# A change to a kernel

A Trainium2 kernel in Tile. Each change is traced through the code before it is run; then its result is given, and at the end why.

## The inputs

From the reference program:

~~~python
D_MODEL = 2048
BATCH = 1
SEQ = 256
DEPTH = 2
DEC_BATCH = 8
DEC_SEQ = 1
PAST_LEN = 2048
PAGE_SIZE = 128
N_MIXERS = 2
N_CONV_LAYERS = (DEPTH + 1) // N_MIXERS
N_HGRN_LAYERS = DEPTH // N_MIXERS
D_CONV = D_MODEL
CONV_WIDTH = 31
HGRN_EXPAND = 128
HGRN_HEADS = D_MODEL // HGRN_EXPAND
HGRN_DK = HGRN_EXPAND
HGRN_DV = D_MODEL // HGRN_HEADS
CHUNK = 64
D_FF = 5632
FFN_WIDTH = 3
EPS = 1e-6
kernel_name = "hybrid_conformer_hgrn2_convffn_step"
_drawn_inputs = setup_inputs
def setup_inputs(seed: int = 0) -> dict:
    key = jax.random.key(seed)
    ks = jax.random.split(key, 32)
    def nrm(k, shape, scale):
        return jax.random.normal(k, shape, dtype=jnp.float32) * scale
    D = D_MODEL
    return {
        'x_prompt': nrm(ks[0], (BATCH, SEQ, D), 1.0),
        'x_sample': nrm(ks[1], (DEC_BATCH, DEC_SEQ, D), 1.0),
        'state_conv': nrm(ks[2], (N_CONV_LAYERS, DEC_BATCH, CONV_WIDTH - 1, D_CONV), 0.5),
        'state_hgrn': nrm(ks[3], (N_HGRN_LAYERS, DEC_BATCH, HGRN_HEADS, HGRN_DK, HGRN_DV), 0.3),
        'state_ffn': nrm(ks[4], (DEPTH, DEC_BATCH, FFN_WIDTH - 1, 2 * D_FF), 1.0),
        'norm_mix': 1.0 + nrm(ks[5], (DEPTH, D), 0.02),
        'norm_ffn': 1.0 + nrm(ks[6], (DEPTH, D), 0.02),
        'norm_final': 1.0 + nrm(ks[7], (D,), 0.02),
        'conv_w_pw1': nrm(ks[8], (N_CONV_LAYERS, D, 2 * D_CONV), D ** -0.5),
        'conv_b_pw1': nrm(ks[9], (N_CONV_LAYERS, 2 * D_CONV), 0.02),
        'conv_w_dw': nrm(ks[10], (N_CONV_LAYERS, CONV_WIDTH, D_CONV), CONV_WIDTH ** -0.5),
        'conv_b_dw': nrm(ks[11], (N_CONV_LAYERS, D_CONV), 0.02),
        'conv_ln_g': 1.0 + nrm(ks[12], (N_CONV_LAYERS, D_CONV), 0.02),
        'conv_ln_b': nrm(ks[13], (N_CONV_LAYERS, D_CONV), 0.02),
        'conv_w_pw2': nrm(ks[14], (N_CONV_LAYERS, D_CONV, D), D_CONV ** -0.5),
        'conv_b_pw2': nrm(ks[15], (N_CONV_LAYERS, D), 0.02),
        'hgrn_w_q': nrm(ks[16], (N_HGRN_LAYERS, D, HGRN_HEADS * HGRN_DK), D ** -0.5),
        'hgrn_w_f': nrm(ks[17], (N_HGRN_LAYERS, D, HGRN_HEADS * HGRN_DK), D ** -0.5),
        'hgrn_w_i': nrm(ks[18], (N_HGRN_LAYERS, D, HGRN_HEADS * HGRN_DV), D ** -0.5),
        'hgrn_w_g': nrm(ks[19], (N_HGRN_LAYERS, D, D), D ** -0.5),
        'hgrn_w_o': nrm(ks[20], (N_HGRN_LAYERS, D, D), D ** -0.5),
        'hgrn_lb_raw': nrm(ks[21], (N_HGRN_LAYERS, HGRN_HEADS * HGRN_DK), 1.0),
        'hgrn_norm_g': 1.0 + nrm(ks[22], (N_HGRN_LAYERS, D), 0.02),
        'ffn_w_up': nrm(ks[23], (DEPTH, D, 2 * D_FF), D ** -0.5),
        'ffn_w_dw': nrm(ks[24], (DEPTH, FFN_WIDTH, 2 * D_FF), FFN_WIDTH ** -0.5),
        'ffn_b_dw': nrm(ks[25], (DEPTH, 2 * D_FF), 0.02),
        'ffn_w_down': nrm(ks[26], (DEPTH, D_FF, D), D_FF ** -0.5),
    }
def setup_inputs(seed=0):
    import zlib
    import numpy as np
    out = dict(_drawn_inputs(seed))
    spreads = {}
    factors = {'norm_final': 7.904,
     'conv_ln_g': 3.535,
     'conv_ln_b': 3.67,
     'hgrn_norm_g': 22.235,
     'ffn_b_dw': 2.981,
     'norm_ffn': 2.761,
     'conv_b_pw2': 4.614}
    for name, (base, spread) in spreads.items():
        noise = np.random.default_rng([zlib.crc32(name.encode()), seed]).standard_normal(out[name].shape)
        drawn = base * np.exp(spread * noise) if base else spread * noise
        out[name] = __import__('jax').numpy.asarray(drawn.astype(out[name].dtype))
    for name, factor in factors.items():
        out[name] = (out[name] * factor).astype(out[name].dtype)
    return out
~~~

## The kernel

This version passes the check below. Parts that the changes do not touch are left out, as marked.

~~~python
from contextlib import ExitStack
from itertools import zip_longest
import concourse.bass as bass
import concourse.tile as tile
from concourse import mybir
from concourse._compat import with_exitstack
F32 = mybir.dt.float32
F32R = mybir.dt.float32r
I32 = mybir.dt.int32
AF = mybir.ActivationFunctionType
ALU = mybir.AluOpType
AX = mybir.AxisListType
PSUM = bass.MemoryType.PSUM
DRAM = bass.MemoryType.DRAM
P = 128
D = 2048
KT = D // P
SEQ = 256
NB = 8
T = SEQ + NB
CW = 31
HEADS = 16
DFF = 5632
FT = DFF // P
CHUNKS = 4
FC = FT // CHUNKS
EPS = 1e-6
LV = [0, 1, 2, 4, 8, 16, 32]
_FIELDS = [
    ("norm_mix", 2 * KT), ("lb_raw", KT), ("b_pw1", 2 * KT), ("b_dw", KT), ("ln_g", KT), ("ln_b", KT), ("b_pw2", KT),
    ("norm_ffn", 2 * KT), ("norm_final", KT), ("hgrn_g", KT), ("w_dw", KT * CW),
    ("ffn_w", 2 * 2 * FT * 3), ("ffn_b", 2 * 2 * FT),
]
COL, NPAR = {}, 0
# ... lines 35 to 44 stand in the diff
HGRN, _g = [], 0
for _h in range(HEADS):
    HGRN += [("hf", _h), ("hq", _h), ("hi", _h)]
    if _h in GATE_AFTER:
        HGRN.append(("hg", _g))
        _g += 1
HGRN += [("hg", _h) for _h in range(_g, HEADS)]
# ... lines 52 to 63 stand in the diff
    x = [xall[:, k, :] for k in range(KT)]
    par = cp.tile([P, NPAR], F32, tag="par", name="par")
    cst = cp.tile([P, P + len(LV) * 64], F32, tag="cst", name="cst")
    ones = cp.tile([P, P], F32, tag="ones", name="ones")
    vec.memset(ones, 1.0)
    near = COL["w_dw"]
    nc.sync.dma_start(par[:, :near], a["par"][:, :near])
    ident = cst[:, :P]
    def pcol(name, i):
        c = COL[name] + i
        return par[:, c : c + 1]
    order = []
    for i in range(KT):
        order += [("pw1", i), ("pw1", KT + i)]
    order += [("pw2", i) for i in range(KT)]
    def ffn_order(layer):
        ups = [[(f"up{layer}", j) for f in range(c * FC, c * FC + FC) for j in (f, FT + f)] for c in range(CHUNKS)]
        dns = [[(f"dn{layer}", c * KT + n) for n in range(KT)] for c in range(CHUNKS)]
        seq = ups[0]
        for c in range(1, CHUNKS):
            seq = seq + ups[c] + dns[c - 1]
        return seq + dns[-1]
    order += ffn_order(0)
    order += HGRN
    order += [("ho", i) for i in range(KT)]
    order += ffn_order(1)
    raw, parts = {}, {}
    cnt = dict(load=0, hi=0, lo=0, use=0)
    def depth(key):
        return FC if key[0].startswith("dn") else KT
    def load(between=None):
        if cnt["load"] < len(order):
            key = order[cnt["load"]]
            w = wp.tile([P, KT, P], F32, tag="w", name=f"w_{key[0]}_{key[1]}")
# ... lines 98 to 106 left out
    def split_hi():
        if cnt["hi"] < len(order):
            key = order[cnt["hi"]]
            cnt["hi"] += 1
            if key in NATIVE:
                parts[key] = (raw.pop(key), None)
                return
            kk = depth(key)
            wh = wp.tile([P, KT, P], F32R, tag="wh", name=f"wh_{key[0]}_{key[1]}")
            act.copy(wh[:, :kk, :], raw[key][:, :kk, :])
            parts[key] = (wh, None)
    def split_lo():
        if cnt["lo"] < len(order):
            key = order[cnt["lo"]]
            cnt["lo"] += 1
            if key in NATIVE:
                return
            kk = depth(key)
            wl = wp.tile([P, KT, P], F32R, tag="wl", name=f"wl_{key[0]}_{key[1]}")
            wh = parts[key][0]
            vec.tensor_tensor(out=wl[:, :kk, :], in0=raw.pop(key)[:, :kk, :], in1=wh.bitcast(F32)[:, :kk, :], op=ALU.subtract)
            parts[key] = (wh, wl)
    def upto(what, fn, i):
        while cnt[what] < min(i, len(order)):
            fn()
    todo = [([], [], []) for _ in range(12)]
    def later(slots, fn, last=False, first=False):
        todo[slots][0 if first else 2 if last else 1].append(fn)
    def turn():
        todo.append(([], [], []))
        return todo.pop(0)
    def flush():
        for _ in range(len(todo)):
# ... lines 140 to 142 left out
    def step(pt, ww, k, last, rhs, full):
        wh, wl = ww
        if wl is None:
            pe.matmul(pt[:, :T], wh[:, k, :], full[k], start=(k == 0), stop=last)
# ... lines 147 to 150 left out
        pe.matmul(pt[:, :T], wl[:, k, :], rh, start=False, stop=last)
    def slot(keys, rhs, full=None, ahead=AHEAD):
        upto("hi", split_hi, cnt["use"] + len(keys))
        upto("lo", split_lo, cnt["use"] + len(keys))
        pts = []
        for key in keys:
            assert order[cnt["use"]] == key, (order[cnt["use"]], key)
            cnt["use"] += 1
            pts.append((bank(f"p_{key[0]}_{key[1]}"), parts.pop(key)))
        upto("load", load, cnt["use"] - 1 + LOADS)
        for k in range(depth(keys[0])):
            for pt, ww in pts:
                step(pt, ww, k, k == depth(keys[0]) - 1, rhs, full)
        begin, early, late = turn()
        for fn in begin:
            fn()
        upto("hi", split_hi, cnt["use"] + ahead)
        for fn in early:
            fn()
        upto("lo", split_lo, cnt["use"] + ahead)
        for fn in late:
            fn()
        return [pt for pt, _ in pts]
    def rsqrt_steps(y, v, t):
        yi = y.bitcast(I32)
        yield vec.tensor_scalar(out=yi, in0=v.bitcast(I32), scalar1=1, scalar2=None, op0=ALU.arith_shift_right)
        yield vec.tensor_scalar(out=yi, in0=yi, scalar1=-1.0, scalar2=float(0x5F3759DF), op0=ALU.mult, op1=ALU.add)
        for _ in range(3):
# ... lines 179 to 182 left out
        for _ in rsqrt_steps(y, v, t):
            pass
    class Stats:
# ... lines 186 to 188 left out
        def square(self, src):
            sq = sp.tile([P, T], F32, tag="sq", name=f"sq_{self.name}_{self.n}", bufs=3)
            act.activation(sq, src, AF.Square)
            return sq
        def add(self, sq):
            self.last = sq
            if self.n == KT - 1 and self.apart:
                return
            if self.n == 0:
                self.acc = sp.tile([P, T], F32, tag="acc", name=f"acc_{self.name}")
                self.first = sq
            else:
                vec.tensor_tensor(out=self.acc, in0=self.first if self.n == 1 else self.acc, in1=sq, op=ALU.add)
            self.n += 1
        def finish(self, pt=None):
            if pt is None:
                pt = ps.tile([P, 512], F32, tag="st", name=f"st_{self.name}", bufs=1)
                pe.matmul(pt[:, :T], ones, self.acc, start=True, stop=True)
            v = sp.tile([P, T], F32, tag="nv", name=f"nv_{self.name}")
            t = sp.tile([P, T], F32, tag="nt", name=f"nt_{self.name}")
            vec.tensor_scalar(out=v, in0=pt[:, :T], scalar1=1.0 / D, scalar2=EPS, op0=ALU.mult, op1=ALU.add)
            rsqrt(self.y, v, t)
    def high(k, src, name, scale=None, h=None):
        if h is None:
            h = sp.tile([P, T], F32R, tag=f"h{k}", name=f"h_{name}_{k}")
        if scale is None:
            act.copy(h, src)
        else:
            act.activation(h, src, AF.Identity, scale=scale)
        return h
    def low(k, src, h, name, scale=None, lo=None):
        if lo is None:
            lo = sp.tile([P, T], F32R, tag=f"l{k}", name=f"l_{name}_{k}")
        if scale is None:
            vec.tensor_tensor(out=lo, in0=src, in1=h.bitcast(F32), op=ALU.subtract)
        else:
            vec.scalar_tensor_tensor(out=lo, in0=src, scalar=scale, in1=h.bitcast(F32), op0=ALU.mult, op1=ALU.subtract)
        return h, lo
    def residual(n, pt, st, hl, name, scale, bias=None):
        hold = {}
        def add():
            if bias is None:
                vec.tensor_tensor(out=x[n], in0=x[n], in1=pt[:, :T], op=ALU.add)
            else:
                vec.scalar_tensor_tensor(out=x[n], in0=pt[:, :T], scalar=bias, in1=x[n], op0=ALU.add, op1=ALU.add)
            if st is not None:
                hold["sq"] = st.square(x[n])
            if hl is not None:
                hl.append(high(n, x[n], name, scale(n)))
            elif st is not None:
                act.activation(x[n], x[n], AF.Identity, scale=pcol("norm_final", n))
        def rest():
            if hl is not None:
                hl[n] = low(n, x[n], hl[n], name, scale(n))
            if st is not None:
                st.add(hold["sq"])
        later(0, add)
        later(0, rest, last=True)
    lb = cp.tile([P, KT], F32, tag="lb", name="lb")
    lbc = cp.tile([P, KT], F32, tag="lbc", name="lbc")
    def lower_bounds():
        r = par[:, COL["lb_raw"] : COL["lb_raw"] + KT].unsqueeze(2)
        e = cp.tile([P, KT, 1], F32, tag="e", name="e")
        vec.tensor_reduce(out=lb, in_=r, axis=AX.X, op=ALU.max)
        vec.tensor_tensor(out=e, in0=r, in1=lb.unsqueeze(2), op=ALU.subtract)
        act.activation(e, e, AF.Exp)
        vec.tensor_reduce(out=lb, in_=e, axis=AX.X, op=ALU.add)
        vec.reciprocal(lb, lb)
        vec.tensor_tensor(out=e, in0=e, in1=lb.unsqueeze(2), op=ALU.mult)
        vec.tensor_tensor(out=lb, in0=e[:, :, 0], in1=e[:, :, 0], op=ALU.subtract)
        vec.tensor_scalar(out=lbc, in0=lb, scalar1=-1.0, scalar2=1.0, op0=ALU.mult, op1=ALU.add)
    with ExitStack() as ph:
        gp = ph.enter_context(tc.tile_pool(name="gp", bufs=1))
        cstate = gp.tile([P, KT, CW - 1, NB], F32, tag="cstate", name="cstate")
        lower_bounds()
        load(lambda k: nc.sync.dma_start(xall[:, k : k + 4, :], a["x"][:, k : k + 4, :]))
        upto("load", load, 2)
        nc.sync.dma_start(par[:, near:], a["par"][:, near:])
        upto("load", load, 3)
        nc.sync.dma_start(cstate, a["cs"])
        st = Stats("mix0")
        xr = []
        for k in range(KT):
            sq = st.square(x[k])
            t = sp.tile([P, T], F32, tag=f"h{k}", name=f"xr{k}")
            vec.tensor_scalar(out=t, in0=x[k], scalar1=pcol("norm_mix", k), scalar2=None, op0=ALU.mult)
            st.add(sq)
            xr.append(t)
        csum = gp.tile([P, KT, NB], F32, tag="csum", name="csum")
        ulast = gp.tile([P, KT, CW - 1 + NB], F32, tag="ulast", name="ulast")
        wall = par[:, COL["w_dw"] : COL["w_dw"] + KT * CW].rearrange("p (k j) -> p k j", j=CW)
        def conv_state():
            vec.tensor_tensor(out=cstate, in0=cstate, in1=wall[:, :, : CW - 1].unsqueeze(3).to_broadcast((P, KT, CW - 1, NB)),
                              op=ALU.mult)
# ... lines 283 to 288 stand in the diff
        def summed(i):
            sq = m.pop(("sq", i))
            if i == 0:
                m["d"] = gp.tile([P, T], F32, tag="dsum", name="dsum")
                m["q"] = gp.tile([P, T], F32, tag="qsum", name="qsum")
                vec.tensor_copy(m["d"], c[i])
                vec.tensor_copy(m["q"], sq)
            else:
                vec.tensor_tensor(out=m["d"], in0=m["d"], in1=c[i], op=ALU.add)
                vec.tensor_tensor(out=m["q"], in0=m["q"], in1=sq, op=ALU.add)
        def sigmoid(i, pg):
            sg = m["sg", i] = gp.tile([P, T], F32, tag="sg", name=f"sg{i}", bufs=2)
            if i == 0:
                vec.tensor_tensor(out=sg, in0=pg[:, :T], in1=st.y, op=ALU.mult)
                pg = sg
# ... lines 304 to 361 stand in the diff
                m["s"] = sp.tile([P, T], F32, tag="acc", name="s0")
                vec.tensor_tensor(out=m["s"], in0=c[0], in1=c[1], op=ALU.add)
            elif 1 < i < NM:
                vec.tensor_tensor(out=m["s"], in0=m["s"], in1=ci, op=ALU.add)
            if i == NM - 1:
                later(0, centre, last=True)
            if i > NM:
                summed(i)
        def centre():
            pm = ps.tile([P, 512], F32, tag="st", name="pm0", bufs=1)
            pe.matmul(pm[:, :T], ones, m["s"], start=True, stop=True)
            m["m0"] = gp.tile([P, T], F32, tag="m0", name="m0")
            act.mul(m["m0"], pm[:, :T], 1.0 / (NM * P))
        def catch_up():
            for j in range(NM + 1):
                vec.tensor_tensor(out=c[j], in0=c[j], in1=m["m0"], op=ALU.subtract)
                square(j)
                if j > 0:
                    summed(j - 1)
            summed(NM)
        xg = []
        def normalise():
            st.finish()
            for k in range(KT):
# ... lines 386 to 409 stand in the diff
            if i == NM:
                later(2, catch_up, last=True)
# ... lines 412 to 418 stand in the diff
        p1 = ps.tile([P, 512], F32, tag="st", name="p_mu", bufs=1)
        p2 = bank("p_var")
        for pt, own, last in (p1, m["d"], c[-1]), (p2, m["q"], m["sq", KT - 1]):
            pe.matmul(pt[:, :T], ones, own, start=True, stop=False)
            pe.matmul(pt[:, :T], ones, last, start=False, stop=True)
        act.activation(tmp, p1[:, :T], AF.Square, scale=1.0 / D)
        act.mul(mu, p1[:, :T], 1.0 / D)
        vec.scalar_tensor_tensor(out=var, in0=p2[:, :T], scalar=1.0 / D, in1=tmp, op0=ALU.mult, op1=ALU.subtract)
        vec.tensor_scalar(out=var, in0=var, scalar1=EPS, scalar2=None, op0=ALU.add)
        upto("hi", split_hi, cnt["use"] + 3)
        halves = [tuple(z[:, lo : lo + T // 2] for z in (rl, var, tmp)) for lo in (0, T // 2)]
        for _ in zip(*[rsqrt_steps(*z) for z in halves]):
            pass
        hl = []
        lows = gp.tile([P, KT, T], F32R, tag="cstate", name="lows")
        for i in range(KT):
            vec.tensor_tensor(out=c[i], in0=c[i], in1=mu, op=ALU.subtract)
            vec.tensor_tensor(out=c[i], in0=c[i], in1=rl, op=ALU.mult)
            act.activation(c[i], c[i], AF.Silu, scale=pcol("ln_g", i), bias=pcol("ln_b", i))
            hl.append(high(i, c[i], "ln", h=gp.tile([P, T], F32R, tag=f"xg{i}", name=f"h_ln_{i}")))
            if i == KT // 2:
                upto("lo", split_lo, cnt["use"] + 3)
        def lowers():
            for i in range(KT):
                hl[i] = low(i, c[i], hl[i], "ln", lo=lows[:, i, :])
# ... lines 444 to 446 left out
        for g in [[0, 1]] + [[n] for n in range(2, KT)]:
            pts = slot([("pw2", n) for n in g], hl, c)
            for n, pt in zip(g, pts):
                residual(n, pt, st, nxt, "ffn0", lambda k: pcol("norm_ffn", k), pcol("b_pw2", n))
        flush()
        hl = nxt
    def conv_ffn(layer, hl, rs, scale):
        rstd = rs.y
        with ExitStack() as ph:
            fp = ph.enter_context(tc.tile_pool(name="fp", bufs=2))
            f1 = ph.enter_context(tc.tile_pool(name="f1", bufs=1))
            old = [f1.tile([P, 2 * FT, NB], F32, tag=f"old{r}", name=f"old{layer}_{r}") for r in range(2)]
# ... lines 459 to 465 left out
            def state():
                vec.tensor_tensor(out=pre, in0=old[0], in1=wv[:, :, 0:1].to_broadcast((P, 2 * FT, NB)), op=ALU.mult)
                vec.tensor_tensor(out=old[0], in0=old[1], in1=wv[:, :, 1:2].to_broadcast((P, 2 * FT, NB)), op=ALU.mult)
                vec.tensor_tensor(out=pre, in0=pre, in1=old[0], op=ALU.add)
            later(0, rs.finish, last=True)
            later(0, state, last=True)
            def half(j, which):
                pt, = slot([(f"up{layer}", j)], hl)
                h = fp.tile([P, T], F32, tag="h" + which, name=f"H{layer}_{j}")
                cc = fp.tile([P, T], F32, tag="c" + which, name=f"C{layer}_{j}")
                def evac():
                    vec.tensor_tensor(out=h, in0=pt[:, :T], in1=rstd, op=ALU.mult)
                    act.activation(cc, h, AF.Identity, scale=wv[:, j, 2:3], bias=pcol("ffn_b", layer * 2 * FT + j))
                    act.copy(new[:, j, :], h[:, SEQ - 2 :])
                def conv():
                    for d in (1, 2):
                        vec.scalar_tensor_tensor(out=cc[:, d:SEQ], in0=h[:, : SEQ - d], scalar=wv[:, j, 2 - d : 3 - d],
                                                 in1=cc[:, d:SEQ], op0=ALU.mult, op1=ALU.add)
                    vec.tensor_tensor(out=cc[:, SEQ:], in0=cc[:, SEQ:], in1=pre[:, j, :], op=ALU.add)
# ... lines 485 to 487 left out
            def up(f):
                gh = fp.tile([P, T], F32R, tag="gh", name=f"gh{layer}_{f}", bufs=2 * FC)
                gl = fp.tile([P, T], F32R, tag="gl", name=f"gl{layer}_{f}", bufs=2 * FC)
# ... lines 491 to 493 left out
                def gate():
                    vec.tensor_tensor(out=cu, in0=cg, in1=cu, op=ALU.mult)
                    act.copy(gh, cu)
                later(1, gate)
                later(1, lambda: vec.tensor_tensor(out=gl, in0=cu, in1=gh.bitcast(F32), op=ALU.subtract), last=True)
                return gh, gl
            st = Stats(f"after{layer}", apart=scale is None)
            nxt = None if scale is None else []
            def down(ch, g):
                end = ch == CHUNKS - 1
                for n in range(KT):
                    pt, = slot([(f"dn{layer}", ch * KT + n)], g)
                    residual(n, pt, st if end else None, nxt if end else None, f"after{layer}", scale)
# ... lines 507 to 518 left out
    with ExitStack() as ph:
        hp = ph.enter_context(tc.tile_pool(name="hp", bufs=2))
# ... lines 521 to 523 left out
        later(0, st.finish, last=True)
# ... lines 525 to 528 left out
        AT = [h1.tile([P, 2, P], F32, tag=f"AT{i}", name=f"AT{i}") for i in range(2)]
# ... lines 530 to 534 left out
        def windows():
            for tag in ("acc", "nv"):
                z = sp.tile([P, T], F32, tag=tag, name=f"alone_{tag}")
                vec.memset(z, 0.0)
                alone.append(z)
            m["pos"] = ps.tile([P, 512], F32, tag="st", name="pos", bufs=1)
# ... lines 541 to 545 left out
        def gated_by(b):
            at = G[b][:, 0, 0, 1:]
            n = SEQ // (2 * b)
            return bass.AP(at.tensor, at.offset, [at.ap[0], [2, n], [2 * n - 1, 2]])
        heads = [dict() for _ in range(HEADS)]
# ... lines 551 to 554 left out
        def forget(h, pt):
# ... lines 556 to 562 left out
            act.activation(k, z, AF.Sigmoid, scale=-1.0)
            act.activation(z, z, AF.Sigmoid)
            act.activation(k, k, AF.Identity, scale=lbc[:, h : h + 1])
            act.activation(gated_by(1), z[:, :SEQ].rearrange("p (n s) -> p n s", s=2), AF.Identity,
                           scale=lbc[:, h : h + 1], bias=lb[:, h : h + 1])
            act.activation(fs, z[:, SEQ:], AF.Identity, scale=lbc[:, h : h + 1], bias=lb[:, h : h + 1])
# ... lines 569 to 572 left out
        def doubling(h, lo, hi):
            d = heads[h]
            if lo == 1:
                qk = d["qk"]
                q = qk[:, 0, :]
                vec.tensor_tensor(out=q, in0=d.pop("zq"), in1=q, op=ALU.mult)
                two = lambda t: t[:, :SEQ].rearrange("p (n s) -> p n s", s=2)
                vec.tensor_tensor(out=two(qk[:, 1, :]), in0=two(q), in1=gated_by(1), op=ALU.mult)
                d["R"] = {1: qk[:, 1:3, :]}
            R = d["R"]
            b = lo
            while b < hi:
                n = SEQ // (2 * b)
                g = G[b]
                if 2 * b < SEQ:
                    vec.tensor_tensor(out=gated_by(2 * b), in0=g[:, 0, :, 1].rearrange("p (n s) -> p n s", s=2),
                                      in1=g[:, 1, :, 0].rearrange("p (n s) -> p n s", s=2), op=ALU.mult)
                    R[2 * b] = h1.tile([P, 2, T], F32, tag=f"R{2 * b}", name=f"R{2 * b}_{h}")
                    old, new = (t[:, :, :SEQ].rearrange("p r (n m) -> p r n m", m=b) for t in (R[b], R[2 * b]))
# ... lines 592 to 597 left out
        def value(h, pt):
            d = heads[h]
            v = d["v"] = hp.tile([P, T], F32, tag="v", name=f"v{h}")
            act.copy(v, pt[:, :T])
        def flip(h):
            d = heads[h]
            v = d["v"]
            pv = d["pv"] = bank(f"pv{h}")
            for i in range(2):
                pe.transpose(pv[:, i * P : (i + 1) * P], v[:, i * P : (i + 1) * P], ident)
            pe.transpose(pv[:NB, 2 * P : 3 * P], v[:, SEQ:], ident)
        rtok = h1.tile([P, 3], F32, tag="rtok", name="rtok")
        def turned():
            pr = bank("p_rtok")
            for i in range(2):
                pe.transpose(pr[:, i * P : (i + 1) * P], rstd[:, i * P : (i + 1) * P], ident)
            pe.transpose(pr[:NB, 2 * P : 3 * P], rstd[:, SEQ:], ident)
            act.copy(rtok[:, :2], pr[:, : 2 * P].rearrange("p (i t) -> p i t", i=2)[:, :, 0])
            act.copy(rtok[:NB, 2:3], pr[:NB, 2 * P : 2 * P + 1])
        def rows(h):
            d = heads[h]
            pv = d.pop("pv")
            vs = hp.tile([NB, P], F32, tag="vs", name=f"vs{h}", bufs=1)
            act.activation(vs, pv[:NB, 2 * P : 3 * P], AF.Identity, scale=rtok[:NB, 2:3])
            V = d["V"] = hp.tile([P, 2, P], F32, tag="V", name=f"V{h}", bufs=1)
            for i in range(2):
                act.activation(V[:, i, :], pv[:, i * P : (i + 1) * P], AF.Identity, scale=rtok[:, i : i + 1])
            vd = dp.tile([NB, P], F32, tag="vd", name=f"vd{h}")
            nc.sync.dma_start(vd, vs)
            vb = d["vb"] = hp.tile([P, NB, P], F32, tag="vb", name=f"vb{h}", bufs=1)
            nc.sync.dma_start(vb, vd.rearrange("b v -> (b v)").partition_broadcast(P).rearrange("p (b v) -> p b v", b=NB))
# ... lines 629 to 635 stand in the diff
                for hf in range(2):
                    for i in range(P // B):
                        s = hf * P + i * B
                        pe.matmul(pl[i * B : i * B + B, hf, l, :], key[:, s : s + B], query[:, s : s + B], start=True, stop=True)
            for hf in range(2):
                for r in range(0, P, 64):
                    s = hf * P + r
                    pe.matmul(pa[r : r + B, P + 64 + hf * B : P + 64 + hf * B + B], R[B][:, 1, s : s + B],
                              R[B][:, 0, s + B : s + 64], start=True, stop=True)
            for hf in range(2):
                for i in range(2):
                    r, s = 2 * hf + i, hf * P
                    pe.matmul(pa[r * B : r * B + B, P : P + 64], R[64][:, 1, s + i * B : s + i * B + B],
                              R[64][:, 0, s + 64 : s + P], start=True, stop=True)
            pe.matmul(pa[:, :P], R[128][:, 1, :P], R[128][:, 0, P:SEQ], start=True, stop=True)
            for i, k in enumerate((K, R[128][:, 1, P:SEQ])):
                pe.transpose(pa[:, (2 + i) * P : (3 + i) * P], k, ident)
        def select(h):
            d = heads[h]
            pa, pl, W = d.pop("pa"), d.pop("pl"), AT[h % 2]
            Kt = d["Kt"] = hp.tile([P, 2, P], F32, tag="Kt", name=f"Kt{h}", bufs=1)
            act.copy(Kt, pa[:, 2 * P :].rearrange("p (i k) -> p i k", i=2))
            for hf in range(2):
                act.copy(W[:64, hf, 64:], pa[hf * 64 : hf * 64 + 64, P : P + 64])
            A1 = d["A1"] = hp.tile([P, P], F32, tag="A1", name=f"A1_{h}", bufs=1)
            act.copy(A1, pa[:, :P])
            for r in range(0, P, 64):
                act.copy(W[r : r + B, :, r + B : r + 64], pa[r : r + B, P + 64 : 2 * P].rearrange("p (o t) -> p o t", o=2))
            vec.tensor_tensor(out=pl, in0=pl, in1=mask, op=ALU.mult)
            wd = heads[h]["wd"] = hp.tile([P, 2, B], F32, tag="wd", name=f"wd{h}", bufs=1)
            vec.tensor_reduce(out=wd, in_=pl.rearrange("p o l t -> p o t l"), axis=AX.X, op=ALU.add)
        def place(h):
            for r in range(0, P, B):
                act.copy(AT[h % 2][r : r + B, :, r : r + B], heads[h]["wd"][r : r + B])
        def decay(h):
# ... lines 671 to 673 left out
            act.copy(d["ks"], d["qk"][:, 2, SEQ:])
            act.copy(alone[h % 2][:, HEADS - 1 : 32 * NB : 32], d["qk"][:, 0, SEQ:])
            for b in range(NB):
                act.activation(sm[:, b, :], sm[:, b, :], AF.Identity, scale=fs[:, b : b + 1])
        def sample_state(h):
            d = heads[h]
            k, sm, vb = d["ks"], d["sm"], d["vb"]
            for b in range(NB):
                yield vec.scalar_tensor_tensor(out=sm[:, b, :], in0=vb[:, b, :], scalar=k[:, b : b + 1], in1=sm[:, b, :],
                                               op0=ALU.mult, op1=ALU.add)
            nc.sync.dma_start(a["o_hs"][h].rearrange("p (b v) -> p b v", b=NB), sm)
        def outputs(h):
            d = heads[h]
            Kt, V, A1, W = d["Kt"], d["V"], d["A1"], AT[h % 2]
            po = d["po"] = bank(f"po{h}")
# ... lines 689 to 701 left out
        def squares(h):
            d = heads[h]
            po = d["po"]
            junk = hp.tile([P, P], F32, tag="junk", name=f"junk{h}", bufs=1)
# ... lines 706 to 709 left out
            act.copy(So, po[:, 2 * P : 3 * P])
            nc.sync.dma_start(a["o_hp"][h], So)
        def head_norm(h):
# ... lines 713 to 716 left out
            vec.tensor_scalar(out=ss, in0=ss, scalar1=1.0 / P, scalar2=EPS, op0=ALU.mult, op1=ALU.add)
            yield from rsqrt_steps(d["rr"], ss, tt)
        def sample_state_and_norm(h):
            for _ in zip_longest(sample_state(h), head_norm(h)):
                pass
        def normed(h):
            d = heads[h]
            po, rr = d.pop("po"), d["rr"]
            on = d["on"] = hp.tile([P, 2, P], F32, tag="on", name=f"on{h}", bufs=1)
# ... lines 726 to 756 left out
        def sample_sum():
            m["ps"] = bank("p_so")
            pe.matmul(m["ps"][:, :P], ones, m["sq"], start=True, stop=True)
        def sample_norm():
            two = hp.tile([P, 2, P], F32, tag="V", name="sample_two", bufs=1)
            r, v = two[:, 0, :], two[:, 1, :]
            vec.tensor_scalar(out=v, in0=m["ps"][:, :P], scalar1=1.0 / P, scalar2=EPS, op0=ALU.mult, op1=ALU.add)
            rsqrt(r, v, m["sq"])
            turn = lambda t: t.rearrange("p (g j h) -> p g j h", g=NG, h=HEADS)
            vec.tensor_tensor(out=o2[:, :, SEQ:].rearrange("p h (j g) -> p g j h", g=NG), in0=turn(m["pc"][:, :P]), in1=turn(r),
# ... lines 767 to 774 left out
        def free_lows():
            yield h1.tile([P, T], F32R, tag="G1", name="l_o_G")
            for tag, n in ("qk", 2), ("sm", 2), ("vb", 1):
                for i in range(n):
                    t = hp.tile([P, 3, T], F32R, tag=tag, name=f"l_o_{tag}{i}", bufs=n)
                    yield from (t[:, j, :] for j in range(3))
        his, los = free_highs(), free_lows()
        def parted(last):
            lo, hi = len(ohl), last + 1
            for h in range(lo, hi):
                ohl.append(high(h, o2[:, h, :], "o", h=next(his)))
            for h in range(lo, hi):
                ohl[h] = low(h, o2[:, h, :], ohl[h], "o", lo=next(los))
        def samples_gated(lo, hi):
            assert all(heads[h]["gated"] for h in range(lo, hi))
            vec.tensor_tensor(out=o2[:, lo:hi, SEQ:], in0=o2[:, lo:hi, SEQ:], in1=gss[:, lo:hi, :], op=ALU.mult)
        for name, h in HGRN:
            pt, = slot([(name, h)], hl)
            if name == "hf":
                later(0, lambda h=h, pt=pt: forget(h, pt), first=h > 0)
            elif name == "hq":
                if h == 0:
                    later(0, turned, last=True)
                    later(1, windows, last=True)
                later(0, lambda h=h, pt=pt: query(h, pt), first=True)
                later(0, lambda h=h: doubling(h, 1, 4), last=True)
            elif name == "hi":
                later(0, lambda h=h, pt=pt: value(h, pt), first=True)
                later(0, lambda h=h: doubling(h, 4, SEQ))
                later(1, lambda h=h: flip(h), last=True)
                later(1, lambda h=h: scores(h), last=True)
                later(2, lambda h=h: rows(h), first=True)
                later(2, lambda h=h: select(h))
                later(2, lambda h=h: place(h), last=True)
                later(3, lambda h=h: decay(h))
                later(3, lambda h=h: outputs(h), last=True)
                later(4, lambda h=h: squares(h), first=True)
                later(4, lambda h=h: sample_state_and_norm(h))
                if h < HEADS - 1:
                    later(5, lambda h=h: sample_outputs(h), last=True)
                later(5, lambda h=h: normed(h))
                later(6, lambda h=h: flop(h), last=True)
                later(7, lambda h=h: columns(h), first=True)
                if h == HEADS - 1:
                    later(4, lambda: sample_outputs(HEADS - 1), last=True)
                    later(5, sample_rows, first=True)
                    later(5, sample_columns, last=True)
                    later(6, sample_squares, first=True)
                    later(6, sample_sum, last=True)
                    later(7, sample_norm)
                    later(7, lambda: samples_gated(0, HEADS - 2), last=True)
                    later(8, lambda: samples_gated(HEADS - 2, HEADS), last=True)
            else:
                later(0, lambda h=h, pt=pt: gates(h, pt), first=True)
                later(0, lambda h=h: gated(h))
        flush()
        hl = ohl
        st = Stats("ffn1")
        nxt = []
        later(0, lambda: parted(HEADS - 1))
        for g in [[k] for k in range(KT)]:
            pts = slot([("ho", k) for k in g], hl, [o2[:, h, :] for h in range(HEADS)])
            for k, pt in zip(g, pts):
                residual(k, pt, st, nxt, "ffn1", lambda k: pcol("norm_ffn", KT + k))
        flush()
        hl = nxt
    _, st = conv_ffn(1, hl, st, None)
    with ExitStack() as ph:
        yp = ph.enter_context(tc.tile_pool(name="yp", bufs=1))
        Q = D // 4
        y = [yp.tile([P, D], F32, tag=f"y{i}", name=f"y{i}") for i in range(2)]
        ys = yp.tile([P, KT, NB], F32, tag="ys", name="ys")
        turned = {}
        def turn_back(i, c, pt):
# ... lines 849 to 855 stand in the diff
        for i in range(3):
            for src, first in (st.acc, True), (st.last, False):
                if i < 2:
                    pe.matmul(pt[:, i * P : i * P + 1], src[:, i * P : (i + 1) * P], ones[:, :1], start=first, stop=not first)
# ... lines 860 to 866 stand in the diff
            vec.tensor_scalar(out=v, in0=s, scalar1=1.0 / D, scalar2=EPS, op0=ALU.mult, op1=ALU.add)
            steps.append(rsqrt_steps(z, v, t))
            r.append(z)
        for _ in zip(*steps):
            pass
        for c in range(2, 4):
            for i in range(2):
                turn_back(i, c, bank(f"p_y{i}_{c}"))
        for c in range(4):
            d = slice(c * Q, (c + 1) * Q)
            act.activation(y[0][:, d], turned[0, c], AF.Identity, scale=r[0][:, 0:1])
            vec.tensor_scalar(out=y[1][:, d], in0=turned[1, c], scalar1=r[0][:, 1:2], scalar2=None, op0=ALU.mult)
            if c == 1:
                vec.tensor_tensor(out=ys, in0=xall[:, :, SEQ:], in1=r[1].unsqueeze(1).to_broadcast((P, KT, NB)), op=ALU.mult)
                nc.sync.dma_start(a["o_ys"], ys)
            for i in range(2):
                nc.sync.dma_start(a["o_y"][i * P : (i + 1) * P, d], y[i][:, d])
_OUT_SHAPES = {
    "o_y": (SEQ, D),
    "o_ys": (P, KT, NB),
    "o_conv_old": (P, KT, CW - 2, NB),
    "o_conv_new": (P, KT, CW - 1 + NB),
    "o_hp": (HEADS, P, P),
# ... lines 890 to 893 left out
def _layout(inputs):
# ... lines 895 to 905 left out
    m["cs"] = np.ascontiguousarray(g["state_conv"][0].transpose(2, 1, 0).reshape(KT, P, CW - 1, NB).transpose(1, 0, 2, 3))
    m["hs"] = np.ascontiguousarray(g["state_hgrn"][0].transpose(1, 2, 0, 3)).reshape(HEADS, P, NB * P)
    m["fs"] = np.ascontiguousarray(g["state_ffn"].transpose(0, 2, 3, 1).reshape(2, 2, 2 * FT, P, NB).transpose(0, 1, 3, 2, 4))
    m["pw1"] = tiles(g["conv_w_pw1"][0])
    m["pw2"] = tiles(g["conv_w_pw2"][0])
    for n in "qfig":
        m["h" + n] = tiles(g["hgrn_w_" + n][0])
    m["ho"] = tiles(g["hgrn_w_o"][0])
# ... lines 914 to 917 left out
    cols = {
        "w_dw": g["conv_w_dw"][0].T.reshape(KT, P, CW).transpose(1, 0, 2).reshape(P, KT * CW),
        "b_pw1": chans(g["conv_b_pw1"]), "b_dw": chans(g["conv_b_dw"]), "ln_g": chans(g["conv_ln_g"]),
# ... lines 921 to 926 left out
    m["par"] = np.ascontiguousarray(np.concatenate([cols[n] for n, _ in _FIELDS], axis=1))
# ... lines 928 to 932 left out
def _unpack(r):
    import numpy as np
    new = r["o_conv_new"].transpose(2, 1, 0).reshape(CW - 1 + NB, D)
    cold = r["o_conv_old"].transpose(3, 2, 1, 0).reshape(NB, CW - 2, D)
    fnew = r["o_ffn_new"].transpose(0, 3, 2, 1).reshape(2, 2 + NB, 2 * DFF)
    fold = r["o_ffn_old"].transpose(0, 3, 2, 1).reshape(2, NB, 2 * DFF)
    out = (
        r["o_y"][None],
        r["o_ys"].transpose(2, 1, 0).reshape(NB, 1, D),
        new[: CW - 1][None, None],
        r["o_hp"][None, None],
        fnew[:, None, :2],
        np.concatenate([cold, new[CW - 1 :][:, None]], axis=1)[None],
# ... lines 946 to 961 left out
~~~

## The check

Each version is built for the chip and then run in the instruction-level simulator with its race detector on. The run must end, and the outputs must be finite and agree with the reference within bounds. A version can fail by a data race, a semaphore race, a deadlock, NaN or inf, wrong values, a read of memory that it has not written, or a refusal by the build. The simulator fills memory that was never written with NaN and refuses most reads of bytes that still belong to an earlier tile. Tile gives a tile its slot at its first write; tiles of one tag take their slots in the order in which the code first writes them, while other ready work may be reordered; a deadlock over slots is found when the kernel is built. The race detector takes semaphore waits and drains, with what follows from them, as order. Queue order serves between TensorE's matmuls and transposes, except in the row-tile case below; on another engine it does not order a compute instruction's write after an earlier compute instruction's read, whatever the distance. It also counts as data races, when nothing orders them, two engines on one PSUM bank and 32-partition quadrant, reads included; two matmuls from different row tiles of one tiling mode into one bank and quadrant; and two Pool instructions in which different Q7 cores both read or both write the same 16 partitions, the cores being counted from each operand's start partition. A wait on an engine's compute instruction covers its earlier compute instructions. Most reads of SBUF or PSUM bytes last written under another tensor's name are refused, padding included.

## Change 1, to the kernel above

~~~diff
--- before.py
+++ after.py
@@ -35,10 +35,13 @@
 for _n, _w in _FIELDS:
     COL[_n] = NPAR
     NPAR += _w
-NATIVE = {("pw1", n) for n in range(2 * KT)} | {("pw2", 0), ("pw2", 1), ("ho", 0)}
+SPLIT = range(2, KT - 1)
+NATIVE = {("pw1", n) for n in range(2 * KT) if n - KT not in SPLIT} | {("pw2", 0), ("pw2", 1), ("ho", 0)}
 AHEAD = 2
 LOADS = 4
-TE = 17
+ODD = 8
+FAR = 19
+FAR_LAST, FAR_PE = 12, 17
 B = 32
 NL = len(LV) - 1
 GATE_AFTER = (3, 4, 6, 7, 9, 10, 12, 13, 15)
@@ -52,12 +55,12 @@
 @with_exitstack
 def kernel_body(ctx: ExitStack, tc: tile.TileContext, a: dict):
     nc = tc.nc
-    vec, act, pe = nc.vector, nc.scalar, nc.tensor
-    ctx.enter_context(tc.manual_schedule(engines={mybir.EngineType.PE, mybir.EngineType.Activation, mybir.EngineType.DVE}))
+    vec, act, pe, pool = nc.vector, nc.scalar, nc.tensor, nc.gpsimd
+    ctx.enter_context(tc.manual_schedule(engines={mybir.EngineType.PE, mybir.EngineType.Activation, mybir.EngineType.DVE, mybir.EngineType.Pool}))
     cp = ctx.enter_context(tc.tile_pool(name="cp", bufs=1))
     sp = ctx.enter_context(tc.tile_pool(name="sp", bufs=1))
     wp = ctx.enter_context(tc.tile_pool(name="wp", bufs=3))
-    ps = ctx.enter_context(tc.tile_pool(name="ps", bufs=6, space=PSUM))
+    ps = ctx.enter_context(tc.tile_pool(name="ps", bufs=5, space=PSUM))
     def bank(name):
         return ps.tile([P, 512], F32, tag="pt", name=name)
     xall = cp.tile([P, KT, T], F32, tag="x", name="x")
@@ -283,6 +286,9 @@
             vec.tensor_reduce(out=csum, in_=cstate.rearrange("p k j b -> p k b j"), axis=AX.X, op=ALU.add)
         NM = 4
         c, m = [], {}
+        us = [gp.tile([P, CW - 1 + T], F32, tag=f"u{i}", name=f"u{i}") for i in range(3)]
+        for t in us:
+            pool.memset(t[:, : CW - 1], 0.0)
         def square(i):
             sq = m["sq", i] = sp.tile([P, T], F32, tag="sq", name=f"sq_ln_{i}", bufs=3)
             act.activation(sq, c[i], AF.Square)
@@ -304,58 +310,78 @@
             act.activation(sg, pg[:, :T], AF.Sigmoid, bias=pcol("b_pw1", KT + i))
         def glu(i, pa):
             sg = m.pop(("sg", i))
-            u = gp.tile([P, T], F32, tag="u", name=f"u{i}", bufs=3)
+            u = us[i % 3][:, CW - 1 :]
             if i == 0:
                 vec.tensor_tensor(out=u, in0=pa[:, :T], in1=st.y, op=ALU.mult)
                 pa = u
             vec.scalar_tensor_tensor(out=u, in0=pa[:, :T], scalar=pcol("b_pw1", i), in1=sg, op0=ALU.add, op1=ALU.mult)
             m[i] = u
+            act.copy(ulast[:, i, :], u[:, SEQ - CW + 1 :])
+        def weight(i, d):
+            return pcol("w_dw", i * CW + CW - 1 - d)
+        def tap(i, dst, d, first):
+            vec.scalar_tensor_tensor(out=dst[:, d - first : SEQ - first], in0=m[i][:, : SEQ - d], scalar=weight(i, d),
+                                     in1=dst[:, d - first : SEQ - first], op0=ALU.mult, op1=ALU.add)
+        def begin_sums(i):
+            u, padded = m[i], us[i % 3]
+            both = ps.tile([P, 512], F32, tag="pl", name=f"sums{i}", bufs=2)
+            even, odd = m["even", i], m["odd", i] = both[:, :T], both[:, T : T + SEQ - ODD]
+            act.activation(even, u, AF.Identity, scale=weight(i, 0), bias=pcol("b_dw", i))
+            act.activation(odd, u[:, : SEQ - ODD], AF.Identity, scale=weight(i, ODD))
+            last = i == KT - 1
+            top = FAR_LAST if last else FAR
+            far = m["far", i] = gp.tile([P, T], F32, tag="far", name=f"far{i}", bufs=2)
+            two = gp.tile([P, 2, SEQ - FAR_LAST], F32, tag="two", name=f"two{i}")[:, :, : SEQ - top]
+            if i <= NM:
+                pool.memset(far, 0.0)
+            else:
+                act.mul(far, m["m0"], -1.0)
+            def product(out, d):
+                act.activation(out, padded[:, CW - 1 + top - d : CW - 1 + SEQ - d], AF.Identity, scale=weight(i, d))
+            for d in range(top, FAR_PE if last else CW):
+                if d < top + 2:
+                    product(two[:, d - top, :], d)
+                elif (d - top) % 2 == 0:
+                    more = gp.tile([P, 2, SEQ - FAR_LAST], F32, tag="more", name=f"more{i}_{d}", bufs=2)[:, :, : SEQ - top]
+                    product(more[:, 0, :], d)
+                    if last and d == FAR_PE - 1:
+                        pool.tensor_tensor(out=two[:, 0, :], in0=two[:, 0, :], in1=more[:, 0, :], op=ALU.add)
+                else:
+                    product(more[:, 1, :], d)
+                    pool.tensor_tensor(out=two, in0=two, in1=more, op=ALU.add)
+            for r in range(2):
+                pool.tensor_tensor(out=far[:, top:SEQ], in0=far[:, top:SEQ], in1=two[:, r, :], op=ALU.add)
+            vec.tensor_tensor(out=even[:, SEQ:], in0=even[:, SEQ:], in1=csum[:, i, :], op=ALU.add)
+            near = [d for d in range(1, ODD)], [d for d in range(ODD + 1, top)]
+            while len(near[1]) > len(near[0]) + 1:
+                near[0].append(near[1].pop())
+            m["taps", i] = [t for pair in zip_longest(*near) for t in ((even, pair[0], 0), (odd, pair[1], ODD)) if t[1]]
+        def taps(i, n):
+            for dst, d, first in m["taps", i][:n]:
+                tap(i, dst, d, first)
+            m["taps", i] = m["taps", i][n:]
+        def end_sums(i):
+            assert not m.pop(("taps", i))
+            even, odd, far = m.pop(("even", i)), m.pop(("odd", i)), m.pop(("far", i))
             ci = gp.tile([P, T], F32, tag=f"c{i}", name=f"c{i}")
             c.append(ci)
-            act.activation(ci, u, AF.Identity, scale=pcol("w_dw", i * CW + CW - 1), bias=pcol("b_dw", i))
-            act.copy(ulast[:, i, :], u[:, SEQ - CW + 1 :])
+            vec.tensor_tensor(out=ci, in0=even, in1=far, op=ALU.add)
+            vec.tensor_tensor(out=ci[:, ODD:SEQ], in0=odd, in1=ci[:, ODD:SEQ], op=ALU.add)
+            if i == KT - 1:
+                vec.tensor_tensor(out=ci[:, FAR_PE:SEQ], in0=ci[:, FAR_PE:SEQ], in1=m["pt"][:, FAR_PE:SEQ], op=ALU.add)
+            if i > NM:
+                square(i)
         diag = {}
         def diagonals():
-            free = [sp.tile([P, 2, P], F32, tag=f"l{k}", name=f"diag{k}") for k in range((TE + 1) // 2)]
-            for j in range(TE):
-                diag[j] = free[j // 2][:, j % 2, :]
-                act.activation(diag[j], ident, AF.Identity, scale=pcol("w_dw", (KT - 1) * CW + j))
+            free = gp.tile([P, CW - FAR_PE, P], F32, tag="cstate", name="diag")
+            for d in range(FAR_PE, CW):
+                diag[d] = free[:, d - FAR_PE, :]
+                act.activation(diag[d], ident, AF.Identity, scale=weight(KT - 1, d))
         def diagonal_taps():
             u = m[KT - 1]
             pt = m["pt"] = bank("p_taps")
-            for j in range(TE - 1, -1, -1):
-                d = CW - 1 - j
-                pe.matmul(pt[:, d:SEQ], diag[j], u[:, : SEQ - d], start=(j == TE - 1), stop=(j == 0))
-        def taps(i, lo, hi):
-            u, ci = m[i], c[i]
-            if hi == CW - 1:
-                part = m["part", i] = gp.tile([P, T], F32, tag="part", name=f"part{i}", bufs=2)
-                w = pcol("w_dw", i * CW + CW - 2)
-                if i <= NM:
-                    vec.memset(part[:, :1], 0.0)
-                    vec.tensor_scalar(out=part[:, 1:SEQ], in0=u[:, : SEQ - 1], scalar1=w, scalar2=None, op0=ALU.mult)
-                    vec.tensor_copy(part[:, SEQ:], csum[:, i, :])
-                else:
-                    m0 = m["m0"]
-                    vec.scalar_tensor_tensor(out=part[:, 1:SEQ], in0=u[:, : SEQ - 1], scalar=w, in1=m0[:, 1:SEQ],
-                                             op0=ALU.mult, op1=ALU.subtract)
-                    vec.tensor_scalar(out=part[:, :1], in0=m0[:, :1], scalar1=-1.0, scalar2=None, op0=ALU.mult)
-                    vec.tensor_tensor(out=part[:, SEQ:], in0=csum[:, i, :], in1=m0[:, SEQ:], op=ALU.subtract)
-                hi -= 1
-            for j in range(hi - 1, lo - 1, -1):
-                d = CW - 1 - j
-                dst = ci if d % 2 == 0 else m["part", i]
-                vec.scalar_tensor_tensor(out=dst[:, d:SEQ], in0=u[:, : SEQ - d], scalar=pcol("w_dw", i * CW + j),
-                                         in1=dst[:, d:SEQ], op0=ALU.mult, op1=ALU.add)
-            if lo == TE and i == KT - 1:
-                d = CW - TE
-                vec.tensor_tensor(out=ci, in0=ci, in1=m.pop(("part", i)), op=ALU.add)
-                vec.tensor_tensor(out=ci[:, d:SEQ], in0=ci[:, d:SEQ], in1=m["pt"][:, d:SEQ], op=ALU.add)
-                square(i)
-            elif lo == 0:
-                vec.tensor_tensor(out=ci, in0=ci, in1=m.pop(("part", i)), op=ALU.add)
-                if i > NM:
-                    square(i)
+            for d in range(FAR_PE, CW):
+                pe.matmul(pt[:, d:SEQ], diag[d], u[:, : SEQ - d], start=(d == FAR_PE), stop=(d == CW - 1))
         def gathered(i):
             ci = c[i]
             if i == 1:
@@ -386,24 +412,32 @@
                 g = gp.tile([P, T], F32, tag=f"xg{k}", name=f"xg{k}")
                 vec.tensor_tensor(out=g, in0=xr[k], in1=st.y, op=ALU.mult)
                 xg.append(g)
+        xhl = []
+        def high_parts():
+            xhl.extend(high(k, xg[k], "xg") for k in range(KT))
+        def low_parts():
+            xhl[:] = [low(k, xg[k], xhl[k], "xg") for k in range(KT)]
         later(0, normalise, last=True)
         later(2, conv_state, last=True)
+        later(2, high_parts, last=True)
+        later(3, low_parts)
         for i in range(KT):
             first = i == 0
             if i == 1:
                 nc.sync.dma_start(cst, a["cst"])
                 nc.sync.dma_start(a["o_conv_old"], a["cs"][:, :, 1:, :])
-            pa, = slot([("pw1", i)], None, xr if first else xg)
-            pg, = slot([("pw1", KT + i)], None, xr if first else xg, ahead=AHEAD if i < KT - 1 else 0)
+            pa, = slot([("pw1", i)], xhl, xr if first else xg)
+            pg, = slot([("pw1", KT + i)], xhl, xr if first else xg, ahead=AHEAD if i < KT - 1 else 0)
             later(0, lambda i=i, pg=pg: sigmoid(i, pg), first=True)
             later(0, lambda i=i, pa=pa: glu(i, pa))
+            later(0, lambda i=i: begin_sums(i))
             if i == KT - 1:
                 later(0, diagonal_taps)
-                later(0, lambda i=i: taps(i, TE, 30), last=True)
+                later(0, lambda i=i: (taps(i, CW), end_sums(i)), last=True)
                 continue
-            later(0, lambda i=i: taps(i, 16, 30), last=True)
-            later(1, lambda i=i: taps(i, 3, 16))
-            later(2, lambda i=i: taps(i, 0, 3))
+            later(0, lambda i=i: taps(i, 8), last=True)
+            later(1, lambda i=i: taps(i, CW))
+            later(2, lambda i=i: end_sums(i))
             later(2, lambda i=i: gathered(i), last=True)
             if i == KT - 3:
                 later(0, diagonals, last=True)
@@ -412,7 +446,7 @@
         flush()
         nc.sync.dma_start(a["o_conv_new"], ulast)
         upto("load", load, cnt["use"] + 3)
-        mu = gp.tile([P, T], F32, tag="mu", name="mu")
+        mu = gp.tile([P, T], F32, tag="far", name="mu", bufs=2)
         var = sp.tile([P, T], F32, tag="nv", name="var")
         tmp = sp.tile([P, T], F32, tag="nt", name="tmp")
         rl = sp.tile([P, T], F32, tag="rstd", name="rstd_ln", bufs=2)
@@ -629,7 +663,7 @@
         def scores(h):
             d = heads[h]
             R, qk, K = d["R"], d["qk"], d["K"]
-            pl = d["pl"] = ps.tile([P, 2, NL, B], F32, tag="pl", name=f"pl{h}", bufs=1)
+            pl = d["pl"] = ps.tile([P, 2, NL, B], F32, tag="pl", name=f"pl{h}", bufs=2)
             pa = d["pa"] = bank(f"pa{h}")
             for l, b in enumerate(LV[:NL]):
                 key, query = (qk[:, 2, :], qk[:, 0, :]) if b == 0 else (R[b][:, 1, :], R[b][:, 0, :])
@@ -849,7 +883,6 @@
             turned[i, c] = pt
             for j in range(4):
                 pe.transpose(pt[:, j * P : (j + 1) * P], x[4 * c + j][:, i * P : (i + 1) * P], ident)
-        pl = ps.tile([P, 512], F32, tag="pl", name="p_y", bufs=1)
         pt = ps.tile([P, 512], F32, tag="st", name="p_ss", bufs=1)
         for i in range(2):
             turn_back(i, 0, bank(f"p_y{i}_0"))
@@ -860,7 +893,7 @@
                 else:
                     pe.matmul(pt[:, SEQ:T], ones, src[:, SEQ:], start=first, stop=not first)
         for i in range(2):
-            turn_back(i, 1, bank(f"p_y{i}_1") if i else pl)
+            turn_back(i, 1, ps.tile([P, 512], F32, tag="pl", name=f"p_y{i}_1", bufs=2))
         steps, r = [], []
         for s, w in (pt[:, 0:SEQ:P], 2), (pt[:, SEQ:T], NB):
             v, t, z = (yp.tile([P, w], F32, tag=f"{name}{w}", name=f"final_{name}{w}") for name in "vtr")
~~~

### Trace

1. The hunks in order.
   - Constants: `SPLIT = range(2, KT - 1)` takes ("pw1", 18..30) out of `NATIVE`. `TE` goes. `ODD`, `FAR`, `FAR_LAST` and `FAR_PE` come.
   - Header: `pool` joins the manually scheduled engines, and `ps` bufs drops from 6 to 5.
   - Three padded tiles `us` (tags u0..u2) get a Pool memset of columns 0..29.
   - `glu` writes into `us`. `begin_sums`, `taps`, `end_sums` replace the old `taps`. Tag `pl` (PSUM, bufs 2) holds the sums. Tags `far`, `two` and `more` are new in `gp`. `diag` moves to tag `cstate`.
   - Schedule: `high_parts`, `low_parts`, and new `later` calls for each i.
   - `mu` moves to tag `far`. `scores` and the final `p_y0_1` and `p_y1_1` tiles use `pl` with bufs 2.

2. PSUM count. Tag `pt` holds 5 banks, `st` 1, `pl` 2: 8 in all, which matches the 8 banks per partition. In `both`, `even` is columns 0..263 and `odd` is 264..511, since 264 + 256 - 8 = 512. One bank is exactly filled, and the count closes.

3. Operand legality. Does a Pool instruction meet PSUM? The Trainium skill's PSUM page bars GpSimd from it. The Pool operands are `t`, `far`, `two` and `more`, all from `gp`, so none is in PSUM. The skill page also says a VectorE instruction may take one tensor input from PSUM. `tap` has `in0` in `us` and `in1=dst` in PSUM. `end_sums` adds `even` to `far`, then `odd` to `ci`, then `ci` to `m["pt"]`: one PSUM input each time.

4. Tap arithmetic. For i=0, top=19 and d runs 19..30. d=19 and 20 fill `two`. d=21 fills `more[:, 0]`, d=22 fills `more[:, 1]` and adds, and so on to d=30, with 30-19=11 odd, which adds. The product slice starts at 30+19-d, so for d=30 at column 19, inside the memset padding, and its length is 237.
   The near lists begin as 1..7 and 9..18. 10 > 8 moves 18, giving 8 and 9 entries, 17 taps; with 0 and 8 the set 0..18 is complete. `taps(i, 8)` then `taps(i, CW)` exhausts 17.
   For i=15, top=12: d=12..16 go to `two` with the lone d=16 added to `two[:, 0]`, near is 1..7 and 9..11, and PE takes 17..30. No tap is lost or doubled.

5. Slot order. Could `far` or `pl` with two slots block? `end_sums(i)` sits in the early list of the same turn as `begin_sums(i+1)` and was appended first. At most two sums live at once, and `far` and `pl` have two slots each. `two` has one slot, but Pool's last add for channel i waits on nothing that ACT issues later. `mu` follows far15, when far14 has been released. No cycle appears.

6. `m0`. `begin_sums(5)` reads `m["m0"]`. `gathered(3)` runs at `later(2)` of channel 3, the turn of pa 5; it registers `centre` with `later(0, ..., last=True)`, which lands in the turn of pg 5. `begin_sums(5)` is in the turn of pa 6. The name exists by then.

7. Split gates. Key ("pw1", 18) is first used in turn 5 (pg of i=2). `high_parts` is in turn 2's late list and `low_parts` in turn 3's early list, so `xhl` is full pairs by turn 5. `high` reuses tags h{k} after `xr`, whose readers are turns 0 and 1 and `normalise` in turn 0. This closes.

8. Who writes `csum` before `begin_sums` reads it? The only printed write is `vec.tensor_reduce(out=csum, ...)` inside `conv_state`, registered before the loop by `later(2, conv_state, last=True)`. The new reader is `vec.tensor_tensor(out=even[:, SEQ:], in0=even[:, SEQ:], in1=csum[:, i, :], op=ALU.add)` in `begin_sums`, registered by `later(0, lambda i=i: begin_sums(i))`, with no `last`.
   Counting turns: `conv_state` goes to the third entry of `todo`, list index 2 (late). The slot of ("pw1", 0) pops entry 0, turn 0. The slot of ("pw1", 16) pops entry 1, turn 1. Only then does the loop body of i=0 register `begin_sums(0)` with slot count 0, which is now the former entry 2, list index 1 (early).
   So both belong to turn 2, run by the slot of ("pw1", 1). That slot executes `for fn in early` and, after `split_lo`, `for fn in late`. `begin_sums(0)` is therefore emitted before `conv_state`.

9. Does anything else order it? In the old code the reader sat in `taps(i, 16, 30)` with `last=True`: same late list, appended after `conv_state`, so the write came first. That arrangement is gone. Vector is under `manual_schedule`, so its issue follows the code. Even if it could be reordered, Tile's tracking of accesses sees a read followed by a later write and would make the write wait for the read, not the reverse. `csum` is one tile of tag `csum` in `gp`, with no earlier write. `cstate` is loaded by DMA earlier, but `csum` is a separate tile.
   The read concerns `csum[:, 0, :]`, eight columns by 128 partitions. Channel 1 reads in turn 4, after `conv_state`, and is sound. The fault hits i=0 on every schedule.

10. Remaining places. `diag` under tag `cstate` is 14 x 512 = 7168 bytes, written in the late list of the turn of pa 14, long after `conv_state` last read `cstate`. The `diag` matmuls start at d=17, the widest output, so later ones lie inside it. `p_y0_1` and `p_y1_1` take the two `pl` slots. Nothing further stands out.

11. Weighing. The `csum` read precedes its only write by construction, and no semaphore can supply data not yet produced. The reader meets a tile that no instruction has written. The forecast is a refused or unwritten read. NaN in the sample columns would be its consequence if the read were let through, and a refusal by the builder is a smaller possibility.

Verdict before the run: it reads memory that it has not written, or goes out of bounds (chance of passing: 4 in 100).

### Result

The version read memory that it had not written, or went out of bounds.

~~~text
RuntimeError: Attempt to read data for sbuf tensor csum_186 (id: 51) accessed memory that's uninitialized
~~~

## Trying a fix

Steps 8 and 9 found this fault: `csum_186` in the message is the tile `csum`, which `begin_sums(0)` reads in turn 2 ahead of `conv_state`. The repair must put the write first; moving `conv_state` to that turn's early list keeps the new schedule.

~~~diff
--- before.py
+++ after.py
@@ -419,5 +419,5 @@
             xhl[:] = [low(k, xg[k], xhl[k], "xg") for k in range(KT)]
         later(0, normalise, last=True)
-        later(2, conv_state, last=True)
+        later(2, conv_state)
         later(2, high_parts, last=True)
         later(3, low_parts)
~~~

`conv_state` is registered before the loop, so it now heads turn 2's early list, ahead of `glu(0)` and `begin_sums(0)`, and `csum` is complete at its first read. The `cstate` load is issued before the first slot and needs nothing from turn 2, so no new cycle arises. No tile or byte is added. The remaining risk is a second fault in the PSUM sums or the Pool adds that the early stop hid; their counts close in the printed code. Chance of passing: 86 in 100.

The patched version passed the check.

The pass confirms that `csum` is now written before its first read, and no second fault showed; the patched version was not run on a chip. The patch cures the fault and keeps every part of the change. It gives up an order: Vector now runs `conv_state`, which needs the `cstate` load, before `glu(0)`. By the code, `later(1, conv_state, last=True)` would also put the write first; that was not run.

## Why change 1 failed

The bytes of a tile that a VectorE instruction reads must be written before that read. The rule comes from the check, and the order comes from `slot`, which runs `early` before `late`. Where the read comes first in the code, Tile makes the later write wait for it and never puts the write first. Before the change the reader in `taps(i, 16, 30)` was itself registered with `last=True`, after `conv_state`. By the code, a chip would add stale bytes to channel 0's sample columns (not run).

The trace in hindsight. Step 8 decided it, by placing reader and writer in one turn with the early list ahead of the late one. Step 9 rightly adds that dependency tracking cannot reverse this. The first run settled the doubt of step 11 in favour of a refused read. The trace named no second fault, and the patched version showed none.

To carry over. When a change moves a read or its write among deferred calls, as the read from late to early here, count turns for the first trip and check that the write is still emitted before the read: in an earlier turn, in an earlier list of the same turn, or earlier in the same list.
